# A change to a kernel

A Trainium2 kernel in raw Bass. Each change is traced through the code before it is run; then its result is given, and at the end why.

## The inputs

From the reference program:

~~~python
D_MODEL = 1024
BATCH = 1
SEQ = 512
DEPTH = 1
ATTN_HEADS = 16
ATTN_KV_HEADS = 4
ATTN_HEAD_DIM = 64
ATTN_Q_WIDTH = ATTN_HEADS * ATTN_HEAD_DIM
ATTN_KV_WIDTH = ATTN_KV_HEADS * ATTN_HEAD_DIM
WINDOW = 128
ATTN_BLOCK = 128
DN_HEADS = 8
DN_KEY_DIM = 128
DN_VAL_DIM = 128
DN_QK_WIDTH = DN_HEADS * DN_KEY_DIM
DN_V_WIDTH = DN_HEADS * DN_VAL_DIM
DN_CONV = 4
DN_CONV_CH = 2 * DN_QK_WIDTH + DN_V_WIDTH
DN_CHUNK = 64
PEER_HEADS = 8
PEER_N_KEYS = 128
PEER_N_EXPERTS = PEER_N_KEYS * PEER_N_KEYS
PEER_HALF = 128
PEER_QUERY_DIM = 2 * PEER_HALF
PEER_TOPK = 16
PEER_TOKEN_BLOCK = 128
IN_SIZES = (ATTN_Q_WIDTH, ATTN_KV_WIDTH, ATTN_KV_WIDTH,
            DN_QK_WIDTH, DN_QK_WIDTH, DN_V_WIDTH, DN_V_WIDTH, DN_HEADS, DN_HEADS,
            D_MODEL, D_MODEL)
IN_COLS = sum(IN_SIZES)
EPS = 1e-6
NEG = -1e30
kernel_name = 'hybrid_swa_gdn_peer_block'
_drawn_inputs = setup_inputs
def setup_inputs(seed: int = 0) -> dict:
    key = jax.random.key(seed)
    ks = jax.random.split(key, 22)
    L, D = DEPTH, D_MODEL
    def nrm(k, shape, scale):
        return jax.random.normal(k, shape, jnp.float32) * scale
    dt = jnp.exp(jax.random.uniform(ks[11], (L, DN_HEADS), jnp.float32,
                                    minval=math.log(1e-3), maxval=math.log(1e-1)))
    return {
        'x': nrm(ks[0], (BATCH, SEQ, D), 1.0),
        'c': nrm(ks[1], (BATCH, D), 1.0),
        'w_ada': nrm(ks[2], (L, D, 6 * D), 0.5 * D ** -0.5),
        'b_ada': nrm(ks[3], (L, 6 * D), 0.02),
        'norm1_gain': 1.0 + nrm(ks[4], (L, D), 0.02),
        'w_in': nrm(ks[5], (L, D, IN_COLS), D ** -0.5),
        'attn_q_norm': 1.0 + nrm(ks[6], (L, ATTN_HEAD_DIM), 0.02),
        'attn_k_norm': 1.0 + nrm(ks[7], (L, ATTN_HEAD_DIM), 0.02),
        'attn_sinks': nrm(ks[8], (L, ATTN_HEADS), 1.0),
        'dn_conv_w': nrm(ks[9], (L, DN_CONV, DN_CONV_CH), DN_CONV ** -0.5),
        'dn_a_log': jnp.log(jax.random.uniform(ks[10], (L, DN_HEADS), jnp.float32, minval=1.0, maxval=16.0)),
        'dn_dt_bias': dt + jnp.log(-jnp.expm1(-dt)),
        'dn_out_norm': 1.0 + nrm(ks[12], (L, DN_VAL_DIM), 0.02),
        'w_attn_branch': nrm(ks[13], (L, ATTN_Q_WIDTH, D), ATTN_Q_WIDTH ** -0.5),
        'w_dn_branch': nrm(ks[14], (L, DN_V_WIDTH, D), DN_V_WIDTH ** -0.5),
        'w_out': nrm(ks[15], (L, D, D), D ** -0.5),
        'norm2_gain': 1.0 + nrm(ks[16], (L, D), 0.02),
        'peer_w_q': nrm(ks[17], (L, D, PEER_HEADS * PEER_QUERY_DIM), D ** -0.5),
        'peer_sub_keys': nrm(ks[18], (L, PEER_HEADS, 2, PEER_N_KEYS, PEER_HALF), PEER_HALF ** -0.5),
        'peer_u': nrm(ks[19], (L, PEER_N_EXPERTS, D), D ** -0.5),
        'peer_v': nrm(ks[20], (L, PEER_N_EXPERTS, D), PEER_HEADS ** -0.5),
    }
def setup_inputs(seed=0):
    import zlib
    import numpy as np
    out = dict(_drawn_inputs(seed))
    spreads = {}
    factors = {'b_ada': 3.849,
     'norm1_gain': 8.0,
     'attn_q_norm': 8.0,
     'attn_k_norm': 8.0,
     'attn_sinks': 64.0,
     'dn_a_log': 4.375,
     'dn_out_norm': 23.546,
     'norm2_gain': 48.871}
    for name, (base, spread) in spreads.items():
        noise = np.random.default_rng([zlib.crc32(name.encode()), seed]).standard_normal(out[name].shape)
        drawn = base * np.exp(spread * noise) if base else spread * noise
        out[name] = __import__('jax').numpy.asarray(drawn.astype(out[name].dtype))
    for name, factor in factors.items():
        out[name] = (out[name] * factor).astype(out[name].dtype)
    return out
~~~

## The kernel

This version passes the check below. Parts that the changes do not touch are left out, as marked.

~~~python
from contextlib import ExitStack
import concourse.bass as bass
from concourse import mybir
F32 = mybir.dt.float32
F32R = mybir.dt.float32r
I32 = mybir.dt.int32
U32 = mybir.dt.uint32
ALU = mybir.AluOpType
ACT = mybir.ActivationFunctionType
AX = mybir.AxisListType.X
P = 128
KB = 1024
SEQ = 512
D = 1024
KC = D // P
NT = SEQ // P
QW, KVW = 1024, 256
NH, NKV, HD = 16, 4, 64
DNH, DNK = 8, 128
# ... lines 20 to 26 left out
COL_BA = COL_Z + DNW
COL_GA = COL_BA + 2 * DNH
COL_GB = COL_GA + D
PH, NKEY, TOPK = 8, 128, 16
EPS = 1e-6
NEG = -1e30
LOWEST = -3.4e38
TD = SEQ - P
NA = 52
# ... lines 36 to 39 left out
SLAB = 256
# ... lines 41 to 44 left out
        self.sem, self.n, self.reg, self.per = sem, 0, None, 0
# ... lines 46 to 56 left out
def own(eng, count, ins):
    count.inc(ins)
    eng.wait_ge(count.sem, count.value())
# ... lines 60 to 62 left out
        self.bank = [ctx.enter_context(nc.psum_tensor(f"bank{i}", [P, 512], F32)) for i in range(8)]
        self.small_at = 0
        self.sems = []
    def at(self, name, shape, off, dt=F32):
        return self.nc.alloc_sbuf_tensor_at(name, shape, dt, offset=BASE + int(off * KB))
# ... lines 68 to 75 left out
    def sem(self, name):
        s = self.nc.alloc_semaphore(name)
        self.sems.append(s)
        return s
# ... lines 80 to 84 left out
    m.ident = m.small("ident", [P, P])
    m.ones = m.small("ones", [P, P])
# ... lines 87 to 94 left out
    m.colB = m.small("colB", [P, 99])
# ... lines 96 to 112 left out
    sq = m.at("sq", [P, 2, SEQ], 118)
    rs = m.at("rs", [P, SEQ], 122)
    mean, newton = m.at("mean", [P, SEQ], 128), m.at("newton", [P, SEQ], 130)
    ht = m.at("ht", [P, 2, SEQ], 124)
    bank = m.bank
# ... lines 118 to 127 left out
    w_in = a["w_in"].rearrange("o (k p) n -> p (o k) n", p=P)
# ... lines 129 to 155 left out
        def _(pool):
            nc.gpsimd.memset(m.ident[:], 0.0).then_inc(s_iota, 1)
            nc.gpsimd.memset(m.ones[:], 1.0).then_inc(s_iota, 1)
            nc.gpsimd.memset(m.amask[:], 0.0).then_inc(s_iota, 1)
            nc.gpsimd.iota(xi[:], pattern=[[0, P]], base=0, channel_multiplier=1).then_inc(s_iota, 1)
            nc.gpsimd.iota(yi[:], pattern=[[1, P]], base=0, channel_multiplier=0).then_inc(s_iota, 1)
            pool.wait_ge(s_iota, 5)
            nc.gpsimd.affine_select(out=m.ident[:], in_=m.ident[:], compare_op=ALU.not_equal, fill=1.0, base=0,
                                    pattern=[[-1, P]], channel_multiplier=1).then_inc(s_ident, 1)
            for z in range(2):
                nc.gpsimd.affine_select(out=m.amask[:, z, P:2 * P], in_=m.amask[:, z, P:2 * P], compare_op=ALU.is_ge,
                                        fill=NEG, base=0, pattern=[[-1, P]], channel_multiplier=1).then_inc(s_ident, 1)
            nc.gpsimd.affine_select(out=m.amask[:, 1, 0:P], in_=m.amask[:, 1, 0:P], compare_op=ALU.is_gt,
                                    fill=NEG, base=0, pattern=[[1, P]], channel_multiplier=-1).then_inc(s_ident, 1)
            nc.gpsimd.memset(m.amask[:, 0, 0:P], NEG).then_inc(s_ident, 1)
# ... lines 171 to 199 left out
        def _(act):
            act.wait_ge(s_cols, 1)
            nc.scalar.activation(m.silu_c[:], m.colA[:, 0:KC], ACT.Silu).then_inc(s_sc, 1)
            for k in range(KC):
                act.wait_ge(s_xtc, k + 1)
                if k >= 2:
                    act.wait_ge(s_ms, k - 1)
                nc.scalar.activation(sq[:, k % 2, :], xT[:, k, :], ACT.Square).then_inc(s_sq, 1)
            act.dma_start(m.xT_dram, xT[:].rearrange("p k n -> p (k n)")).then_inc(s_xst, 16)
            act.wait_ge(s_msr, 1)
            nc.scalar.activation(rs[:], rs[:], ACT.Sqrt).then_inc(s_sqrt, 1)
            act.wait_ge(s_modc, ADA_SLABS + 1)
            for k in range(KC):
                act.wait_ge(s_ht, k + 1)
                nc.scalar.activation(ht[:, k % 2, :], ht[:, k % 2, :], ACT.Identity, scale=m.scaled1[:, k:k + 1],
                                     bias=m.mod[:, k:k + 1]).then_inc(s_h, 1)
            act.wait_ge(s_xst, 16)
# ... lines 217 to 272 left out
        self.hi = [m.at(f"{name}_hi{i}", [P, KC, SLAB], split_kb[i], F32R) for i in range(2)]
        self.lo = [m.at(f"{name}_lo{i}", [P, KC, SLAB], split_kb[i] + 8, F32R) for i in range(2)]
# ... lines 275 to 277 left out
        self.ready = m.sem(f"{name}_ready")
        self.read = m.sem(f"{name}_read")
    def load(self, sp, pair, u, first, pieces):
        if not first:
            sp.wait_ge(self.lo_done, pair * 2 + (u - 1))
        for dst, src in pieces:
            sp.dma_start(self.raw[u][:, :, dst], src).then_inc(self.loaded[u], 16)
    def split_hi(self, act, u, s, loads, first):
        act.wait_ge(self.loaded[u], loads)
        if not first:
            act.wait_ge(self.ready, s * 2 - 2)
        self.m.nc.scalar.activation(self.hi[u][:], self.raw[u][:], ACT.Copy).then_inc(self.hi_done, 1)
    def split_lo(self, dve, u, s):
        dve.wait_ge(self.hi_done, s + 1)
        self.m.nc.vector.tensor_tensor(self.lo[u][:], self.raw[u][:], self.hi[u][:].bitcast(F32),
                                       ALU.subtract).then_inc(self.lo_done, 1)
    def multiply(self, pe, u, s, x_hi, x_lo, first):
        pe.wait_ge(self.lo_done, s + 1)
        for half in range(SLAB_BLOCKS):
            b = SLAB_BLOCKS * u + half
            if not first:
                pe.wait_ge(self.read, s * 2 + (half - 3))
            cols = slice(P * half, P * half + P)
            for k in range(KC):
                pe.matmul(self.m.bank[b][:], self.hi[u][:, k, cols], x_hi[:, k, :], start=(k == 0), stop=False)
                pe.matmul(self.m.bank[b][:], self.hi[u][:, k, cols], x_lo[:, k, :], start=False, stop=False)
                last = pe.matmul(self.m.bank[b][:], self.lo[u][:, k, cols], x_hi[:, k, :], start=False,
                                 stop=(k == KC - 1))
            last.then_inc(self.ready, 1)
# ... lines 307 to 311 left out
    m.dn = m.at("dn", [P, 24, SEQ], 128)
# ... lines 313 to 315 left out
    N = 22
# ... lines 317 to 487 left out
def phase_attend(nc, m, a):
    kn = m.at("kn", [P, NKV, SEQ + P], 48)
    sq = m.at("at_sq", [P, 2, SEQ], 58)
# ... lines 491 to 504 left out
    bank = m.bank
# ... lines 506 to 512 left out
    with nc.Block() as block:
        @block.gpsimd
        def _(pool):
            nc.gpsimd.memset(kn[:, :, 0:P], 0.0).then_inc(s_zero, 1)
            nc.gpsimd.memset(m.av[:, 0, :], 0.0).then_inc(s_zero, 1)
            pool.wait_ge(s_prep, 1)
            pool.wait_ge(s_zero, 2)
            def stage(kv, first):
                if not first:
                    pool.wait_ge(s_o, kv * STEPS)
                nc.gpsimd.tensor_copy(qs[:], m.aq[:, bass.ds(kv * 2, 2), :])
                nc.gpsimd.tensor_copy(ks[:], kn[:, bass.ds(kv, 1), :].rearrange("p o n -> p (o n)"))
                nc.gpsimd.tensor_copy(vs[:], m.av[:, :, bass.ds(kv * HD, HD)]).then_inc(s_stage, 1)
            stage(0, True)
            with pool.Fori(1, NKV) as kv:
                stage(kv, False)
# ... lines 529 to 552 left out
                def turn(n):
                    pe.wait_ge(s_prob, kv * STEPS + (n + 1))
                    if not (first and n < 1):
                        pe.wait_ge(s_turned, kv * STEPS + n)
                    for j in range(2 * GRP):
                        last = pe.transpose(bank[4 + j // GRP][:, P * (j % GRP):P * (j % GRP) + P],
                                            sc[n % 2][:, j // 2, P * (j % 2):P * (j % 2) + P], m.ident[:])
                    last.then_inc(s_turn, 1)
# ... lines 561 to 617 left out
        def _(dve):
# ... lines 619 to 660 left out
                def out(n):
                    dve.wait_ge(s_o, kv * STEPS + (n + 1))
                    nc.vector.tensor_copy(m.aq[:, bass.ds(kv * 2, 2), P * n:P * n + P],
                                          bank[6 + n % 2][:, 0:2 * P].rearrange("p (b n) -> p b n", b=2)).then_inc(s_out, 1)
# ... lines 665 to 675 left out
            with dve.Fori(1, NKV) as kv:
# ... lines 677 to 683 stand in the diff
    q1, kb, qg = m.at("q1", full, 56), m.at("kb", full, 60), m.at("qg", full, 64)
    diff, E, Es = m.at("diff", full, 68), m.at("E", full, 72), m.at("Es", full, 76)
    AT, QKT = m.at("AT", full, 80), m.at("QKT", full, 84)
    sq = m.at("dn_sq", [P, 2 * DNH, P], 80)
    kbg, kdec, vb = m.at("kbg", full, 88), m.at("kdec", full, 92), m.at("vb", full, 96)
    inv, invT, prod = m.at("inv", full, 116), m.at("invT", full, 120), m.at("prod", full, 124)
# ... lines 690 to 697 stand in the diff
    ex, ee = m.at("ex", [P, 32], sm + 6 / 32), m.at("ee", [P, 32], sm + 10 / 32)
# ... lines 699 to 707 left out
    gT = m.at("gT", [DNH, SEQ], 52)
    run = m.at("run", [DNH, SEQ], 54)
    off = m.at("off", [DNH, SEQ // 16], 56)
# ... lines 711 to 717 stand in the diff
            body(0, True)
# ... lines 719 to 724 left out
                body(t, False)
# ... lines 726 to 731 stand in the diff
            nc.gpsimd.memset(keep16[:], 1.0).then_inc(z["prep0"], 1)
# ... lines 733 to 756 left out
        def _(pe):
# ... lines 758 to 856 left out
            pe.wait_ge(z["gT"], 1)
            for t in range(NT):
                last = pe.transpose(bank[0][0:DNH, P * t:P * t + P], g[:, t, :], m.ident[:])
            last.then_inc(z["gTd"], 1)
            pe.wait_ge(z["gc"], 1)
            for t in range(NT):
                last = pe.transpose(bank[1][:, DNH * t:DNH * t + DNH], run[:, P * t:P * t + P],
# ... lines 864 to 874 stand in the diff
            act.wait_ge(z["f0"], 1)
            nc.scalar.activation(t1[:], t1[:], ACT.Exp).then_inc(z["prep1"], 1)
            def body(t, first):
# ... lines 878 to 880 left out
                nc.scalar.activation(sq[:, 0:DNH, :], m.dn[:, 0:DNH, tok], ACT.Square).then_inc(z["sq"], 1)
                act.wait_ge(z["ms"], t + 1)
                nc.scalar.activation(ms[:], ms[:], ACT.Sqrt).then_inc(z["rt"], 1)
# ... lines 884 to 887 left out
                for h in range(DNH):
                    kn = bank[2 + h // G][:, P * (h % G):P * (h % G) + P]
                    vn = bank[4 + h // G][:, P * (h % G):P * (h % G) + P]
# ... lines 891 to 898 left out
                act.wait_ge(z["uw"], t * 2 + 2)
# ... lines 900 to 903 left out
                last.then_inc(z["uwe"], 1)
                for c in range(2):
                    act.wait_ge(z["o"], t * 2 + (c + 1))
                    nc.scalar.activation(m.carry[:], m.ones[:, 0:1], ACT.Copy)
# ... lines 908 to 921 stand in the diff
# ... lines 922 to 927 left out
            v.tensor_scalar(t2[:], t2[:], 0.0, None, ALU.max).then_inc(z["f0"], 1)
# ... lines 929 to 968 left out
            def body(t, first):
# ... lines 970 to 974 left out
                v.tensor_scalar(ms[:], bank[0][:, 0:16], EPS, None, ALU.add).then_inc(z["ms"], 1)
# ... lines 976 to 1032 left out
                for cc in range(2):
# ... lines 1034 to 1043 left out
                    last.then_inc(z["vn"], 1)
                    dve.wait_ge(z["st"], t * 2 + (cc + 1))
                    dve.wait_ge(z["o"], t * 2 + (cc + 1))
                    for h in range(DNH):
                        last = v.scalar_tensor_tensor(S[:, h, :], S[:, h, :], ee[:, 16 + 8 * cc + h:17 + 8 * cc + h],
# ... lines 1049 to 1070 stand in the diff
    h2_hi, h2_lo = m.at("h2_hi", [P, KC, SEQ], 16, F32R), m.at("h2_lo", [P, KC, SEQ], 32, F32R)
    m.h2_hi, m.h2_lo = h2_hi, h2_lo
# ... lines 1073 to 1118 stand in the diff
            for k in range(KC):
                pe.wait_ge(z["sq"], k + 1)
# ... lines 1121 to 1155 stand in the diff
                    act.wait_ge(z["ms"], k - 1)
                nc.scalar.activation(sq[:, k % 2, :], m.x2T[:, k, :], ACT.Square).then_inc(z["sq"], 1)
            act.wait_ge(z["msr"], 1)
            nc.scalar.activation(rs[:], rs[:], ACT.Sqrt).then_inc(z["sqrt"], 1)
            for k in range(KC):
# ... lines 1161 to 1209 stand in the diff
                    .then_inc(z["mlo"], 1)
            st.split_lo(dve, 1, OUT + 1)
            dve.wait_ge(z["xt"], 16)
            for s in range(OUT, WQ):
                for half in range(2):
                    k = 2 * (s - OUT) + half
                    dve.wait_ge(st.ready, 2 * s + half + 1)
                    ins = v.scalar_tensor_tensor(m.x2T[:, k, :], bank[2 * (s % 2) + half][:], m.mod[:, 16 + k:17 + k],
                                                 m.x2T[:, k, :], ALU.mult, ALU.add).then_inc(st.read, 1)
# ... lines 1219 to 1222 left out
            v.tensor_scalar(rs[:], bank[6][:], 1.0 / D, EPS, ALU.mult, ALU.add).then_inc(z["msr"], 1)
            dve.wait_ge(z["sqrt"], 1)
            own(dve, c, v.reciprocal(rs[:], rs[:]))
            for k in range(KC + 1):
                if k < KC:
                    v.tensor_tensor(m.h2f[:, k, :], m.x2T[:, k, :], rs[:], ALU.mult).then_inc(z["ht"], 1)
                if k >= 1:
                    j = k - 1
                    dve.wait_ge(z["h"], k)
                    own(dve, c, v.tensor_copy(h2_hi[:, j, :], m.h2f[:, j, :]))
# ... lines 1233 to 1249 stand in the diff
    pu, pf = m.at("pu", [P, PH, TOPK], 168.5, U32), m.at("pf", [P, PH * TOPK, 1], 169)
    gsum = [m.at(f"gsum{i}", [P, PH], 169.5 + i / 16) for i in range(2)]
# ... lines 1252 to 1259 left out
    TB, GT = 32, 4
    Q = TB // GT
    BATCHES = TD // TB
    A = [m.at(f"hot_i{i}", [P, GT, P], 48 + 2 * i) for i in range(4)]
    B = [m.at(f"hot_j{i}", [P, GT, P], 56 + 2 * i) for i in range(4)]
    stage = [m.at(f"g_stage{i}", [P, 32, TB, 4], (64, 88)[i]) for i in range(2)]
    iT, jT, gT = picked
# ... lines 1267 to 1270 left out
    s_u = [m.sem(f"ch_u{i}") for i in range(3)]
    u_dram = a["peer_u"].rearrange("o (i j) d -> i (o j) d", j=NKEY)
    s_h = [m.sem(f"ch_h{i}") for i in range(2)]
    s_st = [m.sem(f"ch_st{i}") for i in range(2)]
    bank = m.bank
# ... lines 1276 to 1284 left out
    def side(n):
        return range(SIDE + 3 * n // 2, SIDE + 3 * (n + 1) // 2)
    GB = 4
    NB = NKEY
    AHEAD = 8
    RING = 4
    u_raw = [m.at(f"u_raw{i}", [P, D], 120 + 4 * i) for i in range(3)]
    v_raw = [m.at(f"vt_raw{i}", [P, D], off) for i, off in enumerate((132, 136, 104, 108))]
    hl = [m.at(f"hl{i}", [P, TD], 176 + 1.5 * i) for i in range(3)]
    x2n = [m.at(f"x2n{i}", [P, D], off) for i, off in enumerate((80, 84, 172, 193))]
    uT_hi = [m.at(f"uT_hi{i}", [P, KC, P], 64 + 8 * i, F32R) for i in range(2)]
    uT_lo = [m.at(f"uT_lo{i}", [P, KC, P], 68 + 8 * i, F32R) for i in range(2)]
    gate = [m.at(f"gate{i}", [P, TD, GB], 88 + 6 * i) for i in range(2)]
# ... lines 1298 to 1318 left out
    h_bank, t_bank = m.bank[6], m.bank[7]
# ... lines 1320 to 1327 left out
    at = [fused.index(n) if not known[n] else n // 2 for n in range(NB)]
    with nc.Block() as block:
        @block.sync
        def _(sp):
            def load(b):
                n = 2 * b + 1 if b < NA else fused[b - NA]
                if b >= NA + 3:
                    sp.wait_ge(x["ut"], 2 * (b - NA - 2))
                elif b >= 3:
                    sp.wait_ge(z["turn"], 2 * (b - 2))
                sp.dma_start(u_raw[b % 3][:], u_dram[:, n, :]).then_inc(s_u[b % 3], 16)
# ... lines 1339 to 1395 left out
        def _(pool):
# ... lines 1397 to 1410 left out
            for s in range(RING, SLOTS + AHEAD):
# ... lines 1412 to 1414 left out
                if e >= 0:
                    if e >= RING:
                        pool.wait_ge(x["add"], e - RING + 1)
                    nc.gpsimd.indirect_dma_start(
                        vg[e % RING][:], None, v_rows,
                        bass.IndirectOffsetOnAxis(m.gidx[:, e:e + 1].bitcast(U32), 0)).then_inc(s_vg[e % RING], 16)
        @block.tensor
        def _(pe):
            def turn_early(b, q):
                if q == 0:
                    pe.wait_ge(s_u[b % 3], 16 * (b // 3 + 1))
                if b:
                    pe.wait_ge(z["uev"], 2 * b + q - 1)
# ... lines 1428 to 1430 left out
                last.then_inc(z["turn"], 1)
            def ahead(i):
                b, j = divmod(i, 10)
                if j % 5 == 0:
                    if b + 1 < NA:
                        turn_early(b + 1, j // 5)
                    return
                k = j - 1 - j // 5
                if k == 0:
                    pe.wait_ge(z["uev"], 2 * b + 2)
# ... lines 1441 to 1494 left out
            for n in range(GROUPS):
# ... lines 1496 to 1504 left out
                for i in side(n):
                    ahead(i)
            for i in range(STEPS - TAIL, STEPS):
                ahead(i)
            def turn(f, q):
                r = (NA + f) % 3
                if q == 0:
                    pe.wait_ge(s_u[r], 16 * ((NA + f) // 3 + 1))
                if 2 * f + q:
                    pe.wait_ge(x["ulo"], 2 * f + q)
                else:
                    pe.wait_ge(z["uev"], 2 * NA)
                for j in range(4):
                    k = 4 * q + j
                    last = pe.transpose(t_bank[:, P * j:P * j + P], u_raw[r][:, P * k:P * k + P], m.ident[:])
                last.then_inc(x["ut"], 1)
            def hidden(f):
                pe.wait_ge(x["ulo"], 2 * f + 2)
                if f:
                    pe.wait_ge(x["gelu"], f)
                else:
                    pe.wait_ge(z["gelu"], NA)
# ... lines 1527 to 1532 left out
            def mixed(n):
                first, last = n == 0, n == NB - 1
# ... lines 1535 to 1539 left out
                for t in range(NT - 1):
                    tok = slice(P * t, P * t + P)
                    for i, (w, v) in enumerate(((w_hi, v_hi), (w_hi, v_lo), (w_lo, v_hi))):
                        for q in range(2):
                            ins = pe.matmul(y_bank[t][q][:], w[n % 2][:, tok], v[n % 2][:, 512 * q:512 * q + 512],
                                            start=(first and i == 0), stop=(last and i == 2))
                    if last and t < NT - 2:
                        ins.then_inc(x["yp"], 1)
                ins.then_inc(x["yp"], 1)
            turn(0, 0)
            turn(0, 1)
            for n in range(NB):
                if not known[n]:
                    f = at[n]
# ... lines 1554 to 1558 left out
                if n:
                    mixed(n - 1)
            mixed(NB - 1)
        @block.scalar
        def _(act):
            def evac(b, q):
                act.wait_ge(z["turn"], 2 * b + q + 1)
                if q == 0 and b >= 2:
                    act.wait_ge(z["hid"], b - 1)
                nc.scalar.activation(uT[b % 2][:, 4 * q:4 * q + 4, :], bank[7 - 2 * q][:].rearrange("p (k n) -> p k n", k=4),
                                     ACT.Copy).then_inc(z["uev"], 1)
            def ahead(i):
                b, j = divmod(i, 10)
                if j % 5 == 0 and b + 1 < NA:
                    evac(b + 1, j // 5)
                if j == 9:
                    act.wait_ge(z["hid"], b + 1)
                    if b >= 2:
                        act.wait_ge(s_h[b % 2], 16 * (b // 2))
# ... lines 1578 to 1619 left out
            for n in range(GROUPS):
# ... lines 1621 to 1625 left out
                if q == 0 and k >= 2:
                    act.wait_ge(s_st[k % 2], 16 * (k // 2))
# ... lines 1628 to 1631 left out
                for i in side(n):
                    ahead(i)
            for i in range(STEPS - TAIL, STEPS):
                ahead(i)
            act.wait_ge(s_st[0], 16 * BATCHES // 2)
            def u_hi(f, q):
                act.wait_ge(x["ut"], 2 * f + q + 1)
                if q == 0 and f >= 2:
                    act.wait_ge(x["h"], f - 1)
                nc.scalar.activation(uT_hi[f % 2][:, 4 * q:4 * q + 4, :], t_bank[:].rearrange("p (k n) -> p k n", k=4),
                                     ACT.Copy).then_inc(x["uhi"], 1)
            def active(g):
                act.wait_ge(x["dot"], 4 * g + 4)
                nc.scalar.activation(h_act[:, 4 * g:4 * g + 4], h_raw[:, 4 * g:4 * g + 4], ACT.Gelu).then_inc(x["act"], 1)
            u_hi(0, 0)
            u_hi(0, 1)
            for n in range(NB):
                f = at[n]
                if not known[n] and f + 1 < NF:
                    u_hi(f + 1, 0)
# ... lines 1652 to 1654 left out
                nc.scalar.activation(v_hi[n % 2][:], v_raw[n % 4][:], ACT.Copy).then_inc(x["vhi"], 1)
# ... lines 1656 to 1667 left out
        def _(dve):
# ... lines 1669 to 1795 left out
            for t in range(NT):
                if t:
                    dve.wait_ge(x["yp"], NB - 1 + t)
                for q in range(2):
                    half = slice(512 * q, 512 * q + 512)
                    src = y_bank[t - 1][q][:] if t else acc[:, half]
                    own(dve, c, v.tensor_tensor(o_nat[t][:, half], src, m.g2row[:, half], ALU.mult))
                    v.tensor_tensor(o_nat[t][:, half], o_nat[t][:, half], x2n[t][:, half], ALU.add).then_inc(x["oe"], 1)
def kernel_program(nc, a, out):
    with ExitStack() as ctx:
        m = Memory(nc, ctx)
        constants(nc, m)
        m.xT_dram = nc.dram_tensor("xT_keep", [P, KC * SEQ], F32, kind="Internal").ap()
        m.h_hi = m.at("h_hi", [P, KC, SEQ], 16, F32R)
        m.h_lo = m.at("h_lo", [P, KC, SEQ], 32, F32R)
        st = Stream(m, "pj", (48, 56), (64, 80))
# ... lines 1812 to 1820 stand in the diff
        phase_peer(nc, m, a, out)
_INS = ['x', 'c', 'w_ada', 'b_ada', 'norm1_gain', 'w_in', 'attn_q_norm', 'attn_k_norm', 'attn_sinks', 'dn_conv_w',
# ... lines 1823 to 1839 left out
~~~

## The check

Each version is built for the chip and then run in the instruction-level simulator with its race detector on. The run must end, and the outputs must be finite and agree with the reference within bounds. A version can fail by a data race, a semaphore race, a deadlock, NaN or inf, wrong values, a read of memory that it has not written, or a refusal by the build. The simulator fills memory that was never written with NaN and refuses most reads of bytes that still belong to an earlier tile. The race detector takes semaphore waits and drains, with what follows from them, as order. Queue order serves between TensorE's matmuls and transposes, except in the row-tile case below; on another engine it does not order a compute instruction's write after an earlier compute instruction's read, whatever the distance. It also counts as data races, when nothing orders them, two engines on one PSUM bank and 32-partition quadrant, reads included; two matmuls from different row tiles of one tiling mode into one bank and quadrant; and two Pool instructions in which different Q7 cores both read or both write the same 16 partitions, the cores being counted from each operand's start partition. A wait on an engine's compute instruction covers its earlier compute instructions. Most reads of SBUF or PSUM bytes last written under another tensor's name are refused, padding included.

## Change 1, to the kernel above

~~~diff
--- before.py
+++ after.py
@@ -677,7 +677,7 @@
                 c.reg, c.per, c.n = kv, per, n - per
                 body(kv, False)
             c.reg, c.n = None, n + per * (NKV - 1)
-def phase_delta(nc, m, a):
+def phase_delta(nc, m, a, st, first_slabs):
     G = 4
     full = [P, DNH, P]
     kTs, vTs = m.at("kTs", full, 48), m.at("vTs", full, 52)
@@ -690,8 +690,6 @@
     u, wT = m.at("u", full, 192), m.at("wT", full, 196)
     vnew = m.at("vnew", full, 60)
     S = m.at("states", [P, DNH, DNK], 200)
-    q_sq = m.at("od_sq", [P, 2, SEQ], 48)
-    frs = m.at("od_rs", [P, DNH, SEQ], 56)
     sm = 13.5
     gs, bs = m.at("gs", [P, DNH], sm), m.at("bs", [P, DNH], sm + 1 / 32)
     ms, r = m.at("dn_ms", [P, 16], sm + 2 / 32), m.at("dn_r", [P, 16], sm + 4 / 32)
@@ -711,7 +709,7 @@
     keep16, keep4 = m.at("keep16", [DNH, SEQ], 58), m.at("keep4", [DNH, SEQ // 16], 60)
     bank = m.bank
     names = ("prep0 prep1 prep stage sq small ms ex rt e nat natev G coef diff edec E Es bck kb bq1 q1 bq2 qg KK AT QK "
-             "QKT P Pm Q D uw uwe wS vn o oe st S f0 gT gTd gc gn fs fm fe fr").split()
+             "QKT P Pm Q D uw uwe wS vn o oe st S f0 gT gTd gc gn").split()
     z = {n: m.sem("dn_" + n) for n in names}
     with nc.Block() as block:
         def loop(eng, body, count=None, per=0):
@@ -726,6 +724,11 @@
             if count is not None:
                 assert count.n == n, (count.n - n, per)
                 count.reg, count.n = None, n + per * (NT - 1)
+        @block.sync
+        def _(sp):
+            sp.wait_ge(z["uw"], 2 * NT)
+            for u, src in enumerate(first_slabs):
+                st.load(sp, 0, u, True, [(slice(0, SLAB), src)])
         @block.gpsimd
         def _(pool):
             nc.gpsimd.memset(S[:], 0.0).then_inc(z["prep0"], 1)
@@ -864,11 +867,6 @@
                                     m.ident[0:DNH, 0:DNH])
             last.then_inc(z["gn"], 1)
             loop(pe, body)
-            for n in range(DNH):
-                pe.wait_ge(z["fs"], n + 1)
-                if n >= 2:
-                    pe.wait_ge(z["fe"], n - 1)
-                pe.matmul(bank[n % 2][:], m.ones[:], q_sq[:, n % 2, :], start=True, stop=True).then_inc(z["fm"], 1)
         @block.scalar
         def _(act):
             nc.scalar.activation(beta[:], m.ba[:, :, 0:DNH], ACT.Sigmoid).then_inc(z["prep1"], 1)
@@ -908,14 +906,6 @@
                     nc.scalar.activation(m.dn[:, 0:DNH, bass.ds(t * P + CHUNK * c, CHUNK)],
                                          bank[4][:].rearrange("p (h n) -> p h n", h=DNH), ACT.Copy).then_inc(z["oe"], 1)
             loop(act, body)
-            act.wait_ge(z["oe"], 2 * NT)
-            for n in range(DNH):
-                if n >= 2:
-                    act.wait_ge(z["fm"], n - 1)
-                nc.scalar.activation(q_sq[:, n % 2, :], m.dn[:, n, :], ACT.Square).then_inc(z["fs"], 1)
-            for n in range(DNH):
-                act.wait_ge(z["fe"], n + 1)
-                nc.scalar.activation(frs[:, n, :], frs[:, n, :], ACT.Sqrt).then_inc(z["fr"], 1)
         @block.vector
         def _(dve):
             c = Count(m.sem("dn_dve"))
@@ -1049,22 +1039,24 @@
                                                       bank[6 + h // G][:, P * (h % G):P * (h % G) + P], ALU.mult, ALU.add)
                     last.then_inc(z["S"], 1)
             loop(dve, body, c, 4)
-            for n in range(DNH):
-                dve.wait_ge(z["fm"], n + 1)
-                v.tensor_scalar(frs[:, n, :], bank[n % 2][:], 1.0 / DNK, EPS, ALU.mult, ALU.add).then_inc(z["fe"], 1)
-            for n in range(DNH):
-                dve.wait_ge(z["fr"], n + 1)
-                own(dve, c, v.reciprocal(frs[:, n, :], frs[:, n, :]))
-                own(dve, c, v.scalar_tensor_tensor(frs[:, n, :], frs[:, n, :], m.colB[:, 96:97], m.z[:, n, :], ALU.mult,
-                                                   ALU.mult))
-                own(dve, c, v.tensor_tensor(m.z[:, n, :], frs[:, n, :], m.dn[:, n, :], ALU.mult))
-def phase_mix(nc, m, a):
-    st = Stream(m, "mx", (164, 192), (148, 80))
+def mix_slabs(a):
+    w_in = a["w_in"].rearrange("o (k p) n -> p (o k) n", p=P)
+    w_a = a["w_attn_branch"].rearrange("o (k p) n -> p (o k) n", p=P)
+    w_b = a["w_dn_branch"].rearrange("o (k p) n -> p (o k) n", p=P)
+    w_o = a["w_out"].rearrange("o (k p) n -> p (o k) n", p=P)
+    w_q = a["peer_w_q"].rearrange("o (k p) n -> p (o k) n", p=P)
+    slabs = []
+    for gate, branch in (((w_in, COL_GA), (w_a, 0)), ((w_in, COL_GB), (w_b, 0))):
+        for i in range(D // SLAB):
+            slabs += [w[:, :, base + SLAB * i:base + SLAB * i + SLAB] for w, base in (gate, branch)]
+    slabs += [w_o[:, :, SLAB * i:SLAB * i + SLAB] for i in range(D // SLAB)]
+    return slabs + [w_q[:, :, SLAB * i:SLAB * i + SLAB] for i in range(2 * D // SLAB)]
+def phase_mix(nc, m, a, st, slabs):
     at, od = m.aq, m.z
-    at_hi, at_lo = m.at("at_hi", [P, KC, SEQ], 48, F32R), m.at("at_lo", [P, KC, SEQ], 64, F32R)
-    od_hi, od_lo = m.at("od_hi", [P, KC, SEQ], 116, F32R), m.at("od_lo", [P, KC, SEQ], 132, F32R)
-    sig_a, sig_b = m.at("sig_a", [P, 2, SEQ], 96), m.at("sig_b", [P, 2, SEQ], 172)
-    part = m.at("part", [P, 2, SEQ], 200)
+    y_hi, y_lo = m.at("y_hi", [P, KC, SEQ], 144, F32R), m.at("y_lo", [P, KC, SEQ], 160, F32R)
+    sig_a, sig_b = m.at("sig_a", [P, 2, SEQ], 96), m.at("sig_b", [P, 2, SEQ], 200)
+    o_sq = m.at("od_sq", [P, 2, SEQ], 192)
+    o_rs = m.at("od_rs", [P, 2, SEQ], 196)
     mix = m.at("mix", [P, KC, SEQ], 100)
     mix_hi, mix_lo = m.at("mix_hi", [P, KC, SEQ], 16, F32R), m.at("mix_lo", [P, KC, SEQ], 32, F32R)
     m.x2T = m.at("x2T", [P, KC, SEQ], 116)
@@ -1073,46 +1065,38 @@
     sq = m.at("x2_sq", [P, 2, SEQ], 96)
     rs = m.at("x2_rs", [P, SEQ], 200)
     m.h2f = m.at("h2f", [P, KC, SEQ], 176)
-    m.qT = m.at("qT", [P, 16, SEQ], 48)
+    m.qT = m.at("qT", [P, 16, SEQ], 132)
     m.sk = m.at("sk", [NKEY, 2 * PH, P], 104)
     m.s_sk = m.sem("mix_sk")
-    NB, OUT, WQ, N = 4, 16, 20, 28
-    w_in = a["w_in"].rearrange("o (k p) n -> p (o k) n", p=P)
-    w_a = a["w_attn_branch"].rearrange("o (k p) n -> p (o k) n", p=P)
-    w_b = a["w_dn_branch"].rearrange("o (k p) n -> p (o k) n", p=P)
-    w_o = a["w_out"].rearrange("o (k p) n -> p (o k) n", p=P)
-    w_q = a["peer_w_q"].rearrange("o (k p) n -> p (o k) n", p=P)
-    z = {n: m.sem("mix_" + n) for n in "hi lo xt mixed mhi mlo x2 sq ms msr sqrt ht h split2".split()}
+    B, OUT, WQ, N = 8, 16, 20, 28
+    z = {n: m.sem("mix_" + n) for n in "ahi alo ohi olo xt mixed mhi mlo x2 sq ms msr sqrt ht h split2 os om oe or on".split()}
     bank = m.bank
     with nc.Block() as block:
         @block.sync
         def _(sp):
-            every = slice(0, SLAB)
-            for i in range(NB):
-                for n, (w, base) in enumerate(((w_in, COL_GA), (w_in, COL_GB), (w_a, 0), (w_b, 0))):
-                    src = w[:, :, SLAB * i + base:SLAB * (i + 1) + base]
-                    st.load(sp, i * 2 + n // 2, n % 2, i == 0 and n < 2, [(every, src)])
-            for s in range(OUT, WQ):
-                st.load(sp, s // 2, s % 2, False, [(every, w_o[:, :, SLAB * (s - OUT):SLAB * (s - OUT + 1)])])
-            sp.wait_ge(st.ready, 2 * OUT)
-            sp.dma_start(m.x2T[:].rearrange("p k n -> p (k n)"), m.xT_dram).then_inc(z["xt"], 16)
-            with sp.Fori(0, (N - WQ) // 2) as i:
-                col = [sp.snap(i * (2 * SLAB) + u * SLAB) for u in range(2)]
-                for u in range(2):
-                    src = w_q[:, :, bass.ds(col[u], SLAB)]
-                    st.load(sp, i + WQ // 2, u, False, [(every, src)])
+            for s in range(2, N):
+                if s == OUT + 2:
+                    sp.wait_ge(st.ready, 2 * OUT)
+                    sp.dma_start(m.x2T[:].rearrange("p k n -> p (k n)"), m.xT_dram).then_inc(z["xt"], 16)
+                st.load(sp, s // 2, s % 2, False, [(slice(0, SLAB), slabs[s])])
             sp.wait_ge(z["mlo"], KC)
             sp.dma_start(m.sk[:], a["peer_sub_keys"].rearrange("o h p k d -> k (o h p) d")).then_inc(m.s_sk, 16)
         @block.tensor
         def _(pe):
-            def quad(i, first):
-                for n, (x_hi, x_lo) in enumerate(((m.h_hi, m.h_lo), (m.h_hi, m.h_lo), (at_hi, at_lo), (od_hi, od_lo))):
-                    if first and n == 2:
-                        pe.wait_ge(z["lo"], 16)
-                    st.multiply(pe, n % 2, i * 4 + n, x_hi, x_lo, first and n < 2)
-            quad(0, True)
-            with pe.Fori(1, NB) as i:
-                quad(i, False)
+            def squares(n):
+                pe.wait_ge(z["os"], n + 1)
+                if n >= 2:
+                    pe.wait_ge(z["oe"], n - 1)
+                pe.matmul(bank[4 + n % 2][:], m.ones[:], o_sq[:, n % 2, :], start=True, stop=True).then_inc(z["om"], 1)
+            for s in range(OUT):
+                if s == 1:
+                    pe.wait_ge(z["alo"], KC)
+                if s == B + 1:
+                    pe.wait_ge(z["olo"], KC)
+                x_hi, x_lo = (y_hi, y_lo) if s % 2 else (m.h_hi, m.h_lo)
+                st.multiply(pe, s % 2, s, x_hi, x_lo, s < 2)
+                if s < DNH:
+                    squares(s)
             pe.wait_ge(z["mlo"], 8)
             for s in range(OUT, WQ):
                 st.multiply(pe, s % 2, s, mix_hi, mix_lo, False)
@@ -1121,35 +1105,50 @@
                 pe.matmul(bank[6][:], m.ones[:], sq[:, k % 2, :], start=(k == 0), stop=(k == KC - 1))\
                     .then_inc(z["ms"], 1)
             pe.wait_ge(z["split2"], 8)
-            with pe.Fori(WQ // 2, N // 2) as i:
-                for u in range(2):
-                    st.multiply(pe, u, i * 2 + u, h2_hi, h2_lo, False)
+            for s in range(WQ, N):
+                st.multiply(pe, s % 2, s, h2_hi, h2_lo, False)
         @block.scalar
         def _(act):
-            st.split_hi(act, 0, 0, 16, True)
-            st.split_hi(act, 1, 1, 16, True)
-            for k in range(2 * KC):
-                hi, src = (at_hi, at) if k < KC else (od_hi, od)
-                nc.scalar.activation(hi[:, k % KC, :], src[:, k % KC, :], ACT.Copy).then_inc(z["hi"], 1)
-            def quad(i, first):
-                for n in range(4):
-                    if n < 2:
-                        for half in range(2):
-                            act.wait_ge(st.ready, i * 8 + (2 * n + half + 1))
-                            if not first and half == 0:
-                                act.wait_ge(z["mixed"], i * 2)
-                            nc.scalar.activation((sig_a, sig_b)[n][:, half, :], bank[2 * n + half][:], ACT.Sigmoid)\
-                                .then_inc(st.read, 1)
-                    st.split_hi(act, n % 2, i * 4 + (n + 2), i * 32 + 16 * ((n + 2) // 2 + 1), False)
-            quad(0, True)
-            with act.Fori(1, NB) as i:
-                quad(i, False)
-            act.wait_ge(st.ready, 2 * OUT)
+            def split(s):
+                st.split_hi(act, s % 2, s, 16 * (s // 2 + 1), s < 2)
+            def gate(s, sig):
+                for half in range(2):
+                    act.wait_ge(st.ready, 2 * s + half + 1)
+                    if s >= 2 and half == 0:
+                        act.wait_ge(z["mixed"], s)
+                    nc.scalar.activation(sig[:, half, :], bank[2 * (s % 2) + half][:], ACT.Sigmoid).then_inc(st.read, 1)
+            def square(n):
+                if n >= 2:
+                    act.wait_ge(z["om"], n - 1)
+                nc.scalar.activation(o_sq[:, n % 2, :], m.dn[:, n, :], ACT.Square).then_inc(z["os"], 1)
+            def root(n):
+                act.wait_ge(z["oe"], n + 1)
+                nc.scalar.activation(o_rs[:, n % 2, :], o_rs[:, n % 2, :], ACT.Sqrt).then_inc(z["or"], 1)
+            split(0)
             for k in range(KC):
-                act.wait_ge(z["mixed"], k + 1)
+                nc.scalar.activation(y_hi[:, k, :], at[:, k, :], ACT.Copy).then_inc(z["ahi"], 1)
+            split(1)
+            square(0)
+            square(1)
+            for s in range(OUT):
+                if s % 2 == 0:
+                    gate(s, sig_a if s < B else sig_b)
+                if s == B - 1:
+                    act.wait_ge(st.ready, 2 * B)
+                    for k in range(KC):
+                        act.wait_ge(z["on"], k + 1)
+                        nc.scalar.activation(y_hi[:, k, :], od[:, k, :], ACT.Copy).then_inc(z["ohi"], 1)
+                if s < OUT - 2:
+                    split(s + 2)
+                if s < DNH:
+                    root(s)
+                if s + 2 < DNH:
+                    square(s + 2)
+            for k in range(KC):
+                act.wait_ge(z["mixed"], B + k + 1)
                 nc.scalar.activation(mix_hi[:, k, :], mix[:, k, :], ACT.Copy).then_inc(z["mhi"], 1)
-            for s in range(WQ - 2, WQ + 2):
-                st.split_hi(act, s % 2, s, 16 * (s // 2 + 1), False)
+            for s in range(OUT, WQ + 2):
+                split(s)
             for k in range(KC):
                 act.wait_ge(z["x2"], k + 1)
                 if k >= 2:
@@ -1161,49 +1160,60 @@
                 act.wait_ge(z["ht"], k + 1)
                 nc.scalar.activation(m.h2f[:, k, :], m.h2f[:, k, :], ACT.Identity, scale=m.scaled2[:, k:k + 1],
                                      bias=m.mod[:, 24 + k:25 + k]).then_inc(z["h"], 1)
-            def out(i, u):
+            for s in range(WQ, N):
                 for half in range(2):
-                    act.wait_ge(st.ready, i * 4 + (2 * u + half + 1))
-                    nc.scalar.activation(m.qT[:, bass.ds(i * 4 + (2 * u + half - 2 * WQ), 1), :]
-                                         .rearrange("p o n -> p (o n)"), bank[2 * u + half][:], ACT.Copy)\
+                    act.wait_ge(st.ready, 2 * s + half + 1)
+                    nc.scalar.activation(m.qT[:, 2 * (s - WQ) + half, :], bank[2 * (s % 2) + half][:], ACT.Copy)\
                         .then_inc(st.read, 1)
-            with act.Fori(WQ // 2, N // 2 - 1) as i:
-                for u in range(2):
-                    out(i, u)
-                    st.split_hi(act, u, i * 2 + (u + 2), i * 16 + 32, False)
-            for u in range(2):
-                out(N // 2 - 1, u)
+                if s + 2 < N:
+                    split(s + 2)
         @block.vector
         def _(dve):
             c = Count(m.sem("mix_dve"))
             v = nc.vector
-            def quad(i, first):
-                for n in range(4):
-                    if first and n == 1:
-                        for k in range(2 * KC):
-                            hi, lo, src = (at_hi, at_lo, at) if k < KC else (od_hi, od_lo, od)
-                            dve.wait_ge(z["hi"], k + 1)
-                            v.tensor_tensor(lo[:, k % KC, :], src[:, k % KC, :], hi[:, k % KC, :].bitcast(F32),
-                                            ALU.subtract).then_inc(z["lo"], 1)
-                    st.split_lo(dve, (n + 1) % 2, i * 4 + (n + 1))
-                    if n == 2:
-                        dve.wait_ge(st.read, i * 8 + 4)
-                        for half in range(2):
-                            dve.wait_ge(st.ready, i * 8 + (5 + half))
-                            v.tensor_tensor(part[:, half, :], bank[half][:], sig_a[:, half, :], ALU.mult)\
-                                .then_inc(st.read, 1)
-                    if n == 3:
-                        for half in range(2):
-                            dve.wait_ge(st.ready, i * 8 + (7 + half))
-                            v.tensor_tensor(sig_b[:, half, :], bank[2 + half][:], sig_b[:, half, :], ALU.mult)\
-                                .then_inc(st.read, 1)
-                            dve.wait_ge(st.read, i * 8 + (7 + half))
-                            v.tensor_tensor(mix[:, bass.ds(i * 2 + half, 1), :].rearrange("p o n -> p (o n)"),
-                                            part[:, half, :], sig_b[:, half, :], ALU.add).then_inc(z["mixed"], 1)
+            def mean(n):
+                dve.wait_ge(z["om"], n + 1)
+                if n >= 2:
+                    dve.wait_ge(z["on"], n - 1)
+                v.tensor_scalar(o_rs[:, n % 2, :], bank[4 + n % 2][:], 1.0 / DNK, EPS, ALU.mult, ALU.add).then_inc(z["oe"], 1)
+            def normed(n):
+                dve.wait_ge(z["or"], n + 1)
+                own(dve, c, v.reciprocal(o_rs[:, n % 2, :], o_rs[:, n % 2, :]))
+                own(dve, c, v.scalar_tensor_tensor(o_rs[:, n % 2, :], o_rs[:, n % 2, :], m.colB[:, 96:97], m.z[:, n, :],
+                                                   ALU.mult, ALU.mult))
+                v.tensor_tensor(m.z[:, n, :], o_rs[:, n % 2, :], m.dn[:, n, :], ALU.mult).then_inc(z["on"], 1)
+            def branch(s):
+                dve.wait_ge(st.read, 2 * s)
+                for half in range(2):
+                    dve.wait_ge(st.ready, 2 * s + half + 1)
+                    k = s - 1 - (B if s > B else 0) + half
+                    if s < B:
+                        v.tensor_tensor(mix[:, k, :], bank[2 + half][:], sig_a[:, half, :], ALU.mult).then_inc(st.read, 1)
+                        dve.wait_ge(st.read, 2 * s + half + 1)
+                        v.engine_nop().then_inc(z["mixed"], 1)
+                    else:
+                        v.tensor_tensor(sig_b[:, half, :], bank[2 + half][:], sig_b[:, half, :], ALU.mult)\
+                            .then_inc(st.read, 1)
+                        dve.wait_ge(st.read, 2 * s + half + 1)
+                        v.tensor_tensor(mix[:, k, :], mix[:, k, :], sig_b[:, half, :], ALU.add).then_inc(z["mixed"], 1)
             st.split_lo(dve, 0, 0)
-            quad(0, True)
-            with dve.Fori(1, NB) as i:
-                quad(i, False)
+            for k in range(KC):
+                dve.wait_ge(z["ahi"], k + 1)
+                v.tensor_tensor(y_lo[:, k, :], at[:, k, :], y_hi[:, k, :].bitcast(F32), ALU.subtract).then_inc(z["alo"], 1)
+            st.split_lo(dve, 1, 1)
+            for s in range(OUT):
+                if s % 2:
+                    branch(s)
+                if s == B:
+                    for k in range(KC):
+                        dve.wait_ge(z["ohi"], k + 1)
+                        v.tensor_tensor(y_lo[:, k, :], od[:, k, :], y_hi[:, k, :].bitcast(F32), ALU.subtract)\
+                            .then_inc(z["olo"], 1)
+                if s + 2 < OUT + 1:
+                    st.split_lo(dve, s % 2, s + 2)
+                if s < DNH:
+                    mean(s)
+                    normed(s)
             for k in range(KC):
                 dve.wait_ge(z["mhi"], k + 1)
                 v.tensor_tensor(mix_lo[:, k, :], mix[:, k, :], mix_hi[:, k, :].bitcast(F32), ALU.subtract)\
@@ -1233,17 +1243,16 @@
                     v.tensor_tensor(h2_lo[:, j, :], m.h2f[:, j, :], h2_hi[:, j, :].bitcast(F32), ALU.subtract)\
                         .then_inc(z["split2"], 1)
                     dve.wait_ge(z["split2"], k)
-            with dve.Fori(WQ // 2, N // 2 - 1) as i:
-                for u in range(2):
-                    st.split_lo(dve, u, i * 2 + (u + 2))
+            for s in range(WQ, N - 2):
+                st.split_lo(dve, s % 2, s + 2)
 def phase_peer(nc, m, a, out):
     NP = 2 * PH
     skT = m.at("skT", [P, NP, NKEY], 88)
     sc = [m.at(f"scores{i}", [P, NP, NKEY], 96 + 8 * i) for i in range(2)]
-    wk = m.at("sc_work", [P, NP, NKEY], 132)
-    cand = m.at("cand", [P, PH, TOPK, TOPK], 140)
-    cwk = m.at("cand_work", [P, PH, TOPK * TOPK], 148)
-    eq = m.at("eq", [P, PH * TOPK, TOPK], 156)
+    wk = m.at("sc_work", [P, NP, NKEY], 48)
+    cand = m.at("cand", [P, PH, TOPK, TOPK], 56)
+    cwk = m.at("cand_work", [P, PH, TOPK * TOPK], 64)
+    eq = m.at("eq", [P, PH * TOPK, TOPK], 72)
     tv, ti, tf = m.at("tv", [P, NP, TOPK], 164), m.at("ti", [P, NP, TOPK], 165, U32), m.at("tf", [P, NP, TOPK], 166)
     best = [m.at(f"best{i}", [P, PH, TOPK], 167 + i / 2) for i in range(2)]
     pos = m.at("pos", [P, PH, TOPK], 168, U32)
@@ -1812,9 +1821,11 @@
         phase_condition(nc, m, a, st)
         phase_project(nc, m, a, st)
         phase_attend(nc, m, a)
-        phase_delta(nc, m, a)
         m.clear()
-        phase_mix(nc, m, a)
+        slabs = mix_slabs(a)
+        st = Stream(m, "mx", (48, 72), (56, 80))
+        phase_delta(nc, m, a, st, slabs[0:2])
+        phase_mix(nc, m, a, st, slabs)
         m.g_dram = nc.dram_tensor("gates", [NKEY // 4, P, TD, 4], F32, kind="Internal").ap()
         m.x2_dram = nc.dram_tensor("x2_keep", [SEQ, D], F32, kind="Internal").ap()
         m.hid_dram = nc.dram_tensor("hid_keep", [NA, P, TD], F32, kind="Internal").ap()
~~~

### Trace

1. Inventory of the diff, in its order.
 - Signatures: `phase_delta` takes `st, first_slabs`.
 - `q_sq`, `frs` and semaphores `fs fm fe fr` are dropped.
 - A new sync body in delta waits `uw >= 2*NT` and loads two slabs with `st.load`.
 - The output-norm loops leave PE, ACT and DVE of delta.
 - `mix_slabs` builds 28 slab sources.
 - Mix tensors move: `y_hi` 144, `y_lo` 160, `sig_b` 200, `o_sq` 192, `o_rs` 196, `qT` 132.
 - New mix semaphores are `ahi alo ohi olo os om oe or on`.
 - The mix order becomes even slab = gate, odd slab = branch. Slabs 0-7 serve attention and 8-15 serve delta. All loops are unrolled, and banks 4 and 5 serve the squares.
 - Peer scratch moves to 48..80.
 - In `kernel_program`, `m.clear()` and the new `Stream` precede delta.

2. Stream space. A slab is 8*256*4 = 8 KiB. `hi0` 56-64, `lo0` 64-72, `hi1` 80-88 and `lo1` 88-96 follow from `split_kb[i]` and `+ 8`. The raw slots at 48-56 and 72-80 (tuple 48, 72) fill the gaps, so nothing within the stream overlaps.

3. Early loads in delta. Slot 0 covers `kTs`, `vTs` (48-56) and slot 1 covers `E`, `Es` (72-80). Does a last-token reader remain after `uw` reaches 8? Later steps such as `wS`, `o` and `st` come after `uw`, and the printed tensors for them are `S`, `vnew` (60) and the PSUM banks. The lines that read `kTs`, `E` and `Es` are left out, so this cannot be closed from print. The name order `QK QKT P Pm Q D uw` suggests they come first.

4. Mix overlays. `m.dn` starts at 128 with 2 KiB per plane. The delta outputs `m.dn[:, 0:8]` end at 144, exactly where `y_hi` begins. `x2T` (116-132) covers planes 0 and 1 of `dn`. Its DMA waits `st.ready >= 32`, which follows `olo`, `ohi` and every `on`. `qT` (132-164) is written from slab 20 on, after the `y` readers, because `ready` has passed 32.

5. The removed ACT wait `act.wait_ge(st.ready, 2 * OUT)`. Can `mix_hi` (16-32) overwrite `h_hi` while PE reads it? The last even slab is 14, and ACT's `gate(14, sig_b)` waits `ready >= 29` and `>= 30`. That covers both halves of the last `h_hi` reader, and slab 15 reads `y`. The suspicion is closed by that wait.

6. `st.read` and `mixed` order. `gate(0)` makes read 1, 2. `branch(1)` waits `read >= 2` and makes 3, 4; each half is followed by a wait on `2*s+half+1` and an increment of `mixed`. `gate(2)` waits `mixed >= 2`, so its increments 5, 6 cannot meet DVE's waits for 3, 4. For s=9, `mixed` goes 9, 10 and `gate(10)` waits 10. PE's slab 3 waits `read` 3 and 4, the values of `branch(1)` on banks 2 and 3. The increments from the two engines are ordered.

7. Writing `mix` over the presumed place of `at`. `branch(1)` waits `ready >= 3`. PE reaches slab 1 only after `alo >= 8`, so DVE's reads of `at` are complete. ACT's reads are covered by the `ahi` waits. The address of `m.aq` is left out, but the wait chain serves wherever it lies.

8. Norm helpers, first trips.
 - ACT does `split(0)`, eight `ahi`, `split(1)`, `square(0)`, `square(1)`. At s=0 it does `gate(0)`, `split(2)` (ready >= 2), `root(0)` (oe >= 1), `square(2)` (om >= 1).
 - DVE at s=0 does `split_lo` of slab 2 (hi_done >= 3), `mean(0)` (om >= 1), `normed(0)` (or >= 1).
 - PE does slab 0, then `squares(0)` (os >= 1).
 - Each side receives what it needs: `oe` 1, then `or` 1, then `on` 1.
 - `o_rs[n%2]` reuse is guarded by `on >= n-1`, bank 4+n%2 by `oe >= n-1`, and `o_sq` by `om >= n-1`.

9. Middle trip s=4. ACT `gate(4)` needs ready 9, 10 and `mixed >= 4`, the latter from `branch(3)`. `split(6)` needs ready 10, `root(4)` needs oe 5, and `square(6)` needs om 5. DVE takes slab 6's lo after hi_done 7, then `mean(4)` with om 5. PE's `squares(4)` needs os 5, given by ACT at s=2. The trip runs through.

10. Trip s=6. ACT does `gate(6)`, `split(8)` (hi_done becomes 9), `root(6)` (or becomes 7). DVE does the slab 8 lo, `mean(6)`, `normed(6)`, so `on` becomes 7. All `square` calls are already issued: `square(7)` ran at ACT's s=5.

11. Trip s=7, where `s == B - 1` with B=8. After `gate` is skipped (odd s), ACT runs `act.wait_ge(st.ready, 2 * B)`. PE can give 16 after slab 7: lo_done 8 exists, and read 13, 14 come from `gate(6)` (13, 14) and the earlier `branch(5)`. Then for k=0..7 ACT waits `z["on"] >= k + 1`. Values 1 to 7 are present. At k=7 it needs `on >= 8`.

12. Who gives `on` 8? Only `normed(7)`, which starts with `dve.wait_ge(z["or"], 8)`. The eighth `or` comes only from `root(7)`, whose position is `if s < DNH: root(s)`, after this copy loop in the same ACT iteration. ACT therefore waits on something it would itself enable later.

13. Could DVE still reach it another way? At s=7 DVE does `branch(7)`, then `st.split_lo(dve, 1, 9)`, which waits `hi_done >= 10`. Ten needs `split(9)`, also after ACT's copy loop. DVE is stuck there even before `mean(7)`, which makes a second closed cycle. PE finishes slab 7 and `squares(7)` (os 8, oe 6), runs slab 8 on lo_done 9, then stops at `olo >= KC`. No other line increments `or`, `hi_done` or `on`.

14. Remaining places. The SP loop also stalls behind `lo_done`, as a consequence. The peer scratch at 48..80 overlays stream slots that are idle by then. The semaphore total after moving `m.clear()` cannot be formed, as the peer list is left out. `engine_nop` carries an increment after a wait on completed work, and the Trainium skill's Vector engine page ("VectorE: DVE Perf Modes") says an `ENGINE_NOP` reaches the engine.

15. Weighing. The early slab loads are a possible race that rests on hidden lines, and the printed names speak against it. The cycle at s=7 is certain on every schedule: ACT waits for `on` 8, which needs `or` 8 and `hi_done` 10, both issued later on ACT's own queue. The forecast is a deadlock in the mix phase.

Verdict before the run: it deadlocks (chance of passing: 3 in 100).

### Result

The version deadlocked.

~~~text
DeadlockException: Deadlock detected!
simulate(): machine quiescent with 7 timeline(s) still parked — deadlock:
  Core 0: ACT waits for DVE, DVE waits for ACT.
  The program has branches, so an instruction said to be still to come may never run.
  Core 0: ACT is stuck at I-5696 (Activation, kernel.py:1140): mix_on (Sem173) is 7 and must be >= 8. DVE I-6007 (TensorTensor, kernel.py:1184) would add 1, but comes 5 instructions after I-5998, where DVE is stuck.
  Core 0: DVE is stuck at I-5998 (TensorTensor, kernel.py:292): mx_hi_done (Sem102) is 9 and must be >= 10. ACT I-5699 (Activation, kernel.py:289) would add 1, but comes 2 instructions after I-5696, where ACT is stuck; 18 more instructions would add to it.
  Core 0: PE is stuck at I-4612 (EventSemaphore, just before kernel.py:302): mix_olo (Sem156) is 0 and must be >= 8. DVE I-6009 (TensorTensor, kernel.py:1210) would add 1, but comes 6 instructions after I-5998, where DVE is stuck; 7 more instructions would add to it.
  Core 0: SP is stuck at I-4093 (DMACopy, kernel.py:284): mx_lo_done (Sem103) is 9 and must be >= 10. DVE I-5998 (TensorTensor, kernel.py:292) would add 1, but DVE is stuck at it; 18 more instructions would add to it.
  Core 0: PL is stuck at I-6211 (EventSemaphore, just before kernel.py:1414): barrier_Pool_Activation_PE_DVE_SP_gather (Sem96) is 0 and must be >= 4. SP I-6208 (Drain, just before kernel.py:1358) would add 1, but comes 20 instructions after I-4093, where SP is stuck; 7 more instructions would add to it.
~~~

## Trying a fix

Steps 11 to 13 found this: ACT's `mix_on` 7 of 8 and DVE's `mx_hi_done` 9 of 10 are that cycle; PE's `mix_olo` follows. The same slip hides later: DVE's `split_lo` of slab 16 precedes `branch(15)`, while ACT's `split(16)` awaits `mixed` 16.

~~~diff
--- before.py
+++ after.py
@@ -1134,4 +1134,10 @@
                 if s % 2 == 0:
                     gate(s, sig_a if s < B else sig_b)
+                if s < OUT - 1:
+                    split(s + 2)
+                if s < DNH:
+                    root(s)
+                if s + 2 < DNH:
+                    square(s + 2)
                 if s == B - 1:
                     act.wait_ge(st.ready, 2 * B)
@@ -1139,14 +1145,8 @@
                         act.wait_ge(z["on"], k + 1)
                         nc.scalar.activation(y_hi[:, k, :], od[:, k, :], ACT.Copy).then_inc(z["ohi"], 1)
-                if s < OUT - 2:
-                    split(s + 2)
-                if s < DNH:
-                    root(s)
-                if s + 2 < DNH:
-                    square(s + 2)
             for k in range(KC):
                 act.wait_ge(z["mixed"], B + k + 1)
                 nc.scalar.activation(mix_hi[:, k, :], mix[:, k, :], ACT.Copy).then_inc(z["mhi"], 1)
-            for s in range(OUT, WQ + 2):
+            for s in range(OUT + 1, WQ + 2):
                 split(s)
             for k in range(KC):
~~~

ACT now gives `hi_done` 10 and `or` 8 before it waits for `on` 8; the `ready` 16 wait still guards `y_hi`. At s=14 it issues `split(16)`, needing `ready` 30, which `gate(14)` has; `hi_done` 17 then frees DVE for `branch(15)`. Starting the later range at 17 keeps one split per slab. The remaining risk is in left-out parts: the addresses of `m.z` and `m.aq`, and the peer phase's overlays, which have not yet run. Chance of passing: 85 in 100.

The patched version passed the check.

The run confirms that the patched order ends and passes; it was not run on a chip. The patch cures the fault: it moves ACT's work, adds no wait and gives up no part of the change. No run tested the `split(16)` hunk alone, so that cycle rests on the printed code. The forecast's risk over left-out addresses did not come about, and no other printed place needs mending.

## Why change 1 failed

The deciding rule comes from the code: each engine meets its waits in program order, so two engines block each other for good when each awaited increment stands behind the other's wait. Before the change the output norm ended inside `phase_delta`, so no wait on it stood among mix's slab splits.

The same rule gives the second fault, at slab 16. In the loop ACT split only up to slab 15, while DVE's bound `s + 2 < OUT + 1` lets it ask for slab 16 at s=14, one trip before `branch(15)` gives the last two `mixed`. ACT asked for all of `mixed` before it split slab 16. Before the change `quad` issued the splits of slabs 16 and 17 ahead of the wait on `mixed`, which kept the two in step.

A chip would hang too; the Trainium skill's hang page lists unsatisfiable waits as a cause.

The trace in hindsight. Steps 11 to 13 decided it, and step 13 names the very wait at which DVE stopped. No step noticed the cycle at slab 16: the trips were followed only up to s=7.

False:
- Step 11, "read 13, 14 come from `gate(6)`", given as slab 7's need. `s*2 + (half - 3)` is 11 and 12 there, both from `branch(5)`; 13 and 14 are slab 8's.
- Step 3, "the printed tensors for them are `S`, `vnew` (60) and the PSUM banks": the printed state update also reads `ee`.

Step 3 rested on left-out lines. The patched version keeps those early loads as they were and passed with the race detector on, which found no race in them. The semaphore total left open in step 14 did not stop the build.

To carry over. When a one-off block of waits is put inside or after a software-pipelined loop, list what the other engine must pass to give its last count, and check that this engine issues its own part of that before its wait for that count, here `split(9)` and `root(7)`, and `split(16)` at the loop's end.
